# A change to a kernel

A Trainium2 kernel in Tile. Each change is traced through the code before it is run; then its result is given, and at the end why.

## The inputs

From the reference program:

~~~python
D_MODEL = 1024
BATCH = 1
SEQ = 512
DEPTH = 1
D_CONV = D_MODEL // 2
CONV_WIDTH = 31
GROUP_DIM = 64
N_HEADS = 8
N_KV_HEADS = 2
HEAD_DIM = 64
D_ATTN = N_HEADS * HEAD_DIM
D_KV = N_KV_HEADS * HEAD_DIM
WINDOW = 128
BLOCK = 128
D_IN = 2 * D_CONV + D_ATTN + 2 * D_KV
N_GROUPS = 4
EXPERTS_PER_GROUP = 8
N_EXPERTS = N_GROUPS * EXPERTS_PER_GROUP
TOP_K = 2
D_EXPERT = D_MODEL // 4
ALPHA = (2.0 * DEPTH) ** 0.25
BETA = (8.0 * DEPTH) ** -0.25
EPS = 1e-5
NEG_INF = -1e30
kernel_name = "hymba_conformer_swa_sink_hmoe_deepnorm_adaln"
_drawn_inputs = setup_inputs
def setup_inputs(seed: int = 0) -> dict:
    key = jax.random.key(seed)
    ks = jax.random.split(key, 32)
    L, D = DEPTH, D_MODEL
    nrm = lambda k, shp, s: jax.random.normal(k, shp, jnp.float32) * s
    col_scale = jnp.concatenate([
        jnp.full((2 * D_CONV,), BETA), jnp.ones((D_ATTN + D_KV,)), jnp.full((D_KV,), BETA)])
    return {
        "x": nrm(ks[0], (BATCH, SEQ, D), 1.0),
        "c": nrm(ks[1], (BATCH, D), 1.0),
        "w_ada": nrm(ks[2], (L, D, 6 * D), 0.5 * D ** -0.5),
        "b_ada": nrm(ks[3], (L, 6 * D), 0.02),
        "w_in": nrm(ks[4], (L, D, D_IN), D ** -0.5) * col_scale,
        "b_in": nrm(ks[5], (L, D_IN), 0.02),
        "conv_w": nrm(ks[6], (L, CONV_WIDTH, D_CONV), CONV_WIDTH ** -0.5),
        "conv_b": nrm(ks[7], (L, D_CONV), 0.02),
        "conv_ln_g": 1.0 + nrm(ks[8], (L, D_CONV), 0.02),
        "conv_ln_b": nrm(ks[9], (L, D_CONV), 0.02),
        "conv_out_g": 1.0 + nrm(ks[10], (L, D_CONV), 0.02),
        "sinks": nrm(ks[11], (L, N_HEADS), 0.5),
        "attn_out_g": 1.0 + nrm(ks[12], (L, D_ATTN), 0.02),
        "w_out": nrm(ks[13], (L, D_CONV + D_ATTN, D), (D_CONV + D_ATTN) ** -0.5 * BETA),
        "b_out": nrm(ks[14], (L, D), 0.02),
        "ln1_g": 1.0 + nrm(ks[15], (L, D), 0.02),
        "ln1_b": nrm(ks[16], (L, D), 0.02),
        "w_router_group": nrm(ks[17], (L, D, N_GROUPS), D ** -0.5),
        "b_router_group": nrm(ks[18], (L, N_GROUPS), 0.01),
        "w_router_expert": nrm(ks[19], (L, D, N_EXPERTS), D ** -0.5),
        "b_router_expert": nrm(ks[20], (L, N_EXPERTS), 0.01),
        "w_gate": nrm(ks[21], (L, N_EXPERTS, D, D_EXPERT), D ** -0.5 * BETA),
        "w_up": nrm(ks[22], (L, N_EXPERTS, D, D_EXPERT), D ** -0.5 * BETA),
        "w_down": nrm(ks[23], (L, N_EXPERTS, D_EXPERT, D), D_EXPERT ** -0.5 * BETA),
        "ln2_g": 1.0 + nrm(ks[24], (L, D), 0.02),
        "ln2_b": nrm(ks[25], (L, D), 0.02),
    }
def setup_inputs(seed=0):
    import zlib
    import numpy as np
    out = dict(_drawn_inputs(seed))
    spreads = {}
    factors = {'b_ada': 4.806,
     'b_in': 5.545,
     'conv_b': 7.882,
     'conv_ln_g': 8.0,
     'conv_ln_b': 8.0,
     'conv_out_g': 8.0,
     'sinks': 8.0,
     'attn_out_g': 8.0,
     'b_out': 8.0,
     'ln1_g': 2.848,
     'ln1_b': 2.85,
     'w_router_group': 4.556,
     'b_router_group': 8.0,
     'w_router_expert': 4.519,
     'b_router_expert': 8.0,
     'w_gate': 4.15,
     'w_up': 3.991,
     'w_down': 4.012,
     'ln2_g': 2.859,
     'ln2_b': 2.806}
    for name, (base, spread) in spreads.items():
        noise = np.random.default_rng([zlib.crc32(name.encode()), seed]).standard_normal(out[name].shape)
        drawn = base * np.exp(spread * noise) if base else spread * noise
        out[name] = __import__('jax').numpy.asarray(drawn.astype(out[name].dtype))
    for name, factor in factors.items():
        out[name] = (out[name] * factor).astype(out[name].dtype)
    return out
~~~

## The kernel

This version passes the check below. Parts that the changes do not touch are left out, as marked.

~~~python
from contextlib import ExitStack
import concourse.bass as bass
import concourse.tile as tile
from concourse import mybir
from concourse.masks import make_identity
from concourse._compat import with_exitstack
F32 = mybir.dt.float32
F32R = mybir.dt.float32r
BF = mybir.dt.bfloat16
F16 = mybir.dt.float16
I32 = mybir.dt.int32
U32 = mybir.dt.uint32
# ... lines 13 to 16 left out
P = 128
SEQ = 512
D = 1024
NB = 4
KD = 8
# ... lines 22 to 30 left out
def hymba_block(ctx, tc, x, c, w_ada, b_ada, w_in, b_in, conv_w, conv_b, conv_ln_g, conv_ln_b,
                conv_out_g, sinks, attn_out_g, w_out, b_out, ln1_g, ln1_b, w_rg, b_rg, w_re, b_re,
# ... lines 33 to 37 left out
    dbg = dbg or {}
    def pool(name, bufs=1, **kw):
        return ctx.enter_context(tc.tile_pool(name=name, bufs=bufs, **kw))
    cst = pool("cst")
    ringG = pool("ringG")
    grp = [ringG.tile([P, 8192], F32, name=f"grp{i}") for i in range(2)]
    dram = pool("dram", space=bass.MemoryType.DRAM)
    ps1 = ExitStack()
    ps = ps1.enter_context(tc.tile_pool(name="ps", bufs=1, space=bass.MemoryType.PSUM))
    mid = ExitStack()
    pm_ = mid.enter_context(tc.tile_pool(name="mid", bufs=1))
    p1 = ExitStack()
    ph = p1.enter_context(tc.tile_pool(name="ph", bufs=1, side="right"))
    pc1 = p1.enter_context(tc.tile_pool(name="cst1", bufs=1, side="right"))
    inp = ExitStack()
    pi = inp.enter_context(tc.tile_pool(name="inp", bufs=1, side="right"))
    def psA(name):
        return ps.tile([P, 512], F32, tag="A", name=name, bufs=4)
    def psB(name):
        return ps.tile([P, 512], F32, tag="B", name=name, bufs=2)
    def pstp(name):
        return ps.tile([P, 512], F32, tag="tp", name=name, bufs=2)
    def w4(name, dt=F32):
        return pr.tile([P, D], dt, tag="w4", name=name, bufs=4)
    def k2(name, dt=F32):
        return ph.tile([P, 512], dt, tag="k2", name=name, bufs=3)
    def bcast(ap, n):
        return bass.AP(tensor=ap.tensor, offset=ap.offset, ap=[[0, n]] + [list(a) for a in ap.ap])
    V, S, G = nc.vector, nc.scalar, nc.gpsimd
    class InOrder:
        def matmul(self, *a, **kw):
            return tc.keep_in_program_order(nc.tensor.matmul(*a, **kw))
        def transpose(self, *a, **kw):
            return tc.keep_in_program_order(nc.tensor.transpose(*a, **kw))
    T = InOrder()
    class Ring:
        def __init__(self, chunks):
            self.ck, self.n, self.todo, self.out, self.end = chunks, len(chunks), [], 0, 0
        def push(self, key, load):
            self.todo.append((key, load))
            self.pump()
        def pump(self):
            while self.todo and self.out < self.end + self.n:
                key, load = self.todo.pop(0)
                i = self.ck[self.out % self.n]
                ck[key] = grp[i // 4][:, i % 4 * 2048:(i % 4 + 1) * 2048]
                load(ck[key])
                self.out += 1
        def done(self, n=1):
            self.end += n
            self.pump()
    ck = {}
    RW, RS = Ring((0, 1, 2)), Ring((4, 5, 6, 3, 7))
    stc = k2("stc")[0:24, 0:P]
    stg = k2("stg")[0:64, 0:P]
    V.memset(stg, 0.0)
    xacc = pc1.tile([P, NB, D], F32, name="xacc")
# ... lines 95 to 120 left out
    cws = k2("cws")[0:TAPS, :]
    later_load(cws, conv_w[0])
    bm = pc1.tile([P, 2, 512], F32, tag="bm", name="bm")
    G.memset(bm, 0.0)
    for s in (1, 2):
        later_load(bm[0:P:32, s - 1, :], b_ada[s * 2048:(s + 1) * 2048].rearrange("(j n) -> j n", j=4))
    sinkb = pc1.tile([P, 8], F32, name="sinkb")
    later_load(sinkb, bcast(sinks[0], P))
    brb = pc1.tile([P, 40], F32, name="brb")
    V.memset(brb[:, 4:8], -3e38)
    later_load(brb[:, 0:4], bcast(b_rg[0], P))
    later_load(brb[:, 8:40], bcast(b_re[0], P))
    wr = pc1.tile([P, KD, 40], F32, name="wr")
# ... lines 134 to 136 left out
    l1g = pc1.tile([P, KD], F32, name="l1g")
    later_load(l1g, ln1_g[0].rearrange("(p k) -> p k", k=KD))
    l1b = pc1.tile([P, KD], F32, name="l1b")
    later_load(l1b, ln1_b[0].rearrange("(p k) -> p k", k=KD))
    def load_ada0(i, h):
        def go(t):
            src = w_ada[4 * h * P:4 * (h + 1) * P, 0:2048].rearrange("(kk p) (v q n) -> p kk v q n", kk=4, v=2, q=4)
            tv = t.rearrange("p (kk v n) -> p kk v n", kk=4, v=2)
            for kk in range(4):
                nc.sync.dma_start(tv[:, kk], src[:, kk, :, i, :])
# ... lines 147 to 149 left out
    def load_in(c0, c1=None):
        def go(t):
            tv = t.rearrange("p (k c) -> p k c", k=KD)
            if c1 is None:
                nc.sync.dma_start(tv, w_in[:, c0:c0 + 256].rearrange("(k p) c -> p k c", p=P))
            else:
                for s, c_ in enumerate((c0, c1)):
                    nc.sync.dma_start(tv[:, :, s * P:(s + 1) * P], w_in[:, c_:c_ + P].rearrange("(k p) c -> p k c", p=P))
# ... lines 158 to 160 left out
    def load_quarter(i):
        cs = slice(i * 256, (i + 1) * 256)
        def load_x():
            nc.sync.dma_start(xacc[:, :, cs], x[:, cs].rearrange("(b p) n -> p b n", p=P))
# ... lines 165 to 170 left out
        for g in range(2):
            tv = ck["u", g].rearrange("p (k c) -> p k c", k=KD)[:, 2 * i:2 * i + 2, :]
            nc.sync.dma_start(tv, w_in[cs, g * DC:g * DC + 256].rearrange("(k p) c -> p k c", p=P))
# ... lines 174 to 179 left out
    identb = pc1.tile([P, P], BF, name="identb")
    G.tensor_copy(identb, ident)
    sel = pc1.tile([P, 1], F32, name="sel")
    V.tensor_reduce(sel, ident[:, 0:P:32], axis=AX.X, op=ALU.add)
    bd = pc1.tile([P, P], F32, name="bd")
# ... lines 185 to 187 left out
    gsc = pc1.tile([P, 1], F32, name="gsc")
    V.memset(gsc, 1.0)
    V.memset(gsc[0:64, :], 1.0 / ALPHA)
    on512 = pc1.tile([P, P], F32, name="on512")
    V.memset(on512, 1.0 / DC)
    onesb = pc1.tile([P, P], BF, name="onesb")
    V.memset(onesb, 1.0)
    triu = pc1.tile([P, P], BF, name="triu")
    G.affine_select(out=triu, in_=onesb, pattern=[[1, P]], compare_op=ALU.is_gt, fill=0.0,
                    base=0, channel_multiplier=-1)
    maskf = k2("maskf")[:, 0:256]
    V.memset(maskf, 0.0)
    G.affine_select(out=maskf[:, 0:128], in_=maskf[:, 0:128], pattern=[[1, P]],
                    compare_op=ALU.is_gt, fill=BIGN, base=0, channel_multiplier=-1)
    G.affine_select(out=maskf[:, 128:256], in_=maskf[:, 128:256], pattern=[[-1, P]],
                    compare_op=ALU.is_ge, fill=BIGN, base=0, channel_multiplier=1)
    maskb = pc1.tile([P, 256], BF, name="maskb")
    G.tensor_copy(maskb, maskf)
    iota1 = cst.tile([P, 800], F16, name="iota1")
    G.iota(iota1, pattern=[[1, 800]], base=0, channel_multiplier=0, allow_small_or_imprecise_dtypes=True)
    iota0 = pc1.tile([P, 32], F32, name="iota0")
    G.iota(iota0, pattern=[[1, 32]], base=0, channel_multiplier=0, allow_small_or_imprecise_dtypes=True)
    epst = pc1.tile([P, 1], F32, name="epst")
# ... lines 211 to 213 left out
    s4 = pc1.tile([P, NB, 2, 4], F32, name="s4")
    for k in range(2):
        G.iota(s4[:, :, k, 0], pattern=[[P, NB]], base=1, channel_multiplier=1, allow_small_or_imprecise_dtypes=True)
    tp = pstp("tp_stc")
    T.transpose(tp[:, 0:24], stc, ident[0:24, 0:24])
    colc = pc1.tile([P, 24], F32, name="colc")
    V.tensor_copy(colc, tp[:, 0:24])
    sil = pc1.tile([P, KD], F32, name="sil")
    S.activation(sil, colc[:, 0:KD], AF.Sigmoid)
    V.tensor_mul(sil, sil, colc[:, 0:KD])
    crep = pc1.tile([P, KD, 32], F32, tag="crep", name="crep")
    V.tensor_copy(crep, sil[:, :, None].to_broadcast([P, KD, 32]))
    bsc1 = pc1.tile([P, KD], F32, name="bsc1")
    V.tensor_scalar(bsc1, colc[:, 16:24], 1.0, None, op0=ALU.add)
    col = pc1.tile([P, 64], F32, name="col")
    cw = pc1.tile([P, NB, 32], F32, name="cw")
# ... lines 230 to 240 left out
    xT = ph.tile([P, KD, SEQ], F32, tag="b16", name="xT", bufs=1)
    def x_t(k):
        tp = pstp("tp_x")
        for b in range(NB):
            T.transpose(tp[:, b * P:(b + 1) * P], xacc[:, b, k * P:(k + 1) * P], ident)
        (V.tensor_copy if k % 2 else S.copy)(xT[:, k, :], tp)
    def ada0(acc, i, h):
        t = ck["a0", i, h].rearrange("p (kk n) -> p kk n", kk=4)
# ... lines 249 to 252 left out
    sh1 = pc1.tile([P, KD], F32, name="sh1")
    sc1 = pc1.tile([P, KD], F32, name="sc1")
    def finish0(acc, i):
        ms = pi.tile([P, 512], F32, tag="ms0", name="ms0")
# ... lines 257 to 260 left out
        ks = slice(2 * i, 2 * i + 2)
        V.tensor_add(sc1[:, ks], pc[:, 2:4], bsc1[:, ks])
        V.tensor_add(sh1[:, ks], pc[:, 0:2], colc[:, 8 + 2 * i:10 + 2 * i])
    hh = pi.tile([P, KD, SEQ], F32R, name="hh")
    hl = pi.tile([P, KD, SEQ], F32R, name="hl")
    def h_hi(k):
        if k % 2:
            V.tensor_scalar(hh[:, k, :], xT[:, k, :], sc1[:, k:k + 1], sh1[:, k:k + 1], op0=ALU.mult, op1=ALU.add)
        else:
            S.activation(hh[:, k, :], xT[:, k, :], AF.Identity, bias=sh1[:, k:k + 1], scale=sc1[:, k:k + 1])
    def h_lo(k):
        V.tensor_scalar(xT[:, k, :], xT[:, k, :], sc1[:, k:k + 1], sh1[:, k:k + 1], op0=ALU.mult, op1=ALU.add)
# ... lines 273 to 276 left out
    vt = pm_.tile([P, NB, P], F32, name="vt")
    units = []
    def src_u(g, half):
        if g < 2:
            return lambda: [ck["u", half].rearrange("p (k c) -> p k c", k=KD)[:, :, g * P:(g + 1) * P]]
        return lambda: [ck["u", g].rearrange("p (k c) -> p k c", k=KD)[:, :, half * P:(half + 1) * P]]
    def src_q(j):
        return lambda: [ck["q", s].rearrange("p (k c) -> p k c", k=KD)[:, :, j * 64:(j + 1) * 64] for s in range(2)]
    def src_kv(half):
        return lambda: [ck["kv",].rearrange("p (k c) -> p k c", k=KD)[:, :, half * P:(half + 1) * P]]
    def split(u, a):
        srcs = units[u][1]()
        hi, lo = [pi.tile([P, 512], F32R, tag="w2", name=n, bufs=8).rearrange("p (k c) -> p k c", k=4)
                  for n in ("whi", "wlo")]
        w = P // len(srcs)
        for i, src in enumerate(srcs):
            cs = slice(i * w, (i + 1) * w)
# ... lines 294 to 299 left out
    def split4(u, i):
        src = units[u][1]()[0][:, 2 * i:2 * i + 2, :]
        t = pi.tile([P, 512], F32R, tag="w2", name="w4", bufs=8).rearrange("p (s k c) -> p s k c", s=2, k=2)
        S.activation(t[:, 0], src, AF.Copy)
        G.tensor_sub(t[:, 1], src, t[:, 0].bitcast(F32))
# ... lines 305 to 316 left out
    def conv_groups(gs):
        yac, yps, left = {}, {}, [NPT * len(gs)]
        def v(g, j):
            if j == 0:
                yac[g] = pstp("yac")
                V.tensor_scalar(yac[g], vp[:, g, 0:SEQ], cw[:, g, 0:1], C("cb", g), op0=ALU.mult, op1=ALU.add)
            else:
                V.scalar_tensor_tensor(yac[g], vp[:, g, j:j + SEQ], cw[:, g, j:j + 1], yac[g],
                                       op0=ALU.mult, op1=ALU.add)
        def p(g, j):
            left[0] -= 1
            if j == 1:
                yps[g] = pm_.tile([P, SEQ], F32, tag="yp", name="yp", bufs=2)
                S.activation(yps[g], vp[:, g, j:j + SEQ], AF.Copy, scale=cw[:, g, j:j + 1])
                return
            t = pm_.tile([P, SEQ], F32, tag="yt", name="yt", bufs=2)
            S.activation(t, vp[:, g, j:j + SEQ], AF.Copy, scale=cw[:, g, j:j + 1])
            G.tensor_tensor(yps[g], yps[g], t, op=ALU.add)
        def m(g):
            while left[0]:
                ptaps.pop(0)()
            V.tensor_tensor(y[:, g, :], yac[g], yps[g], op=ALU.add)
# ... lines 339 to 346 left out
    held = {}
    def post_ua(g, acc):
        held[g] = acc
    def post_ub(g, acc):
        sg = pm_.tile([P, 512], F32, tag="sg", name="sg", bufs=2)
        S.activation(sg, acc, AF.Sigmoid, bias=C("bu", 4 + g))
        V.scalar_tensor_tensor(vp[:, g, 30:], held[g], C("bu", g), sg, op0=ALU.add, op1=ALU.mult)
# ... lines 354 to 363 left out
    def post_v(acc):
        vT = pm_.tile([P, 512], F32, tag="sg", name="vT", bufs=2)
# ... lines 366 to 368 left out
    def v_t():
        tp = pstp("tp_v")
        for b in range(NB):
# ... lines 372 to 382 left out
    def later():
        for s in (1, 2):
            acc = psB(f"ada{s}")
            ms = bm[:, s - 1, :]
            for k in range(KD):
                t = ck["a", s, k]
# ... lines 389 to 393 left out
            if s == 1:
                V.scalar_tensor_tensor(ms, acc, gsc, ms, op0=ALU.mult, op1=ALU.add)
# ... lines 396 to 428 left out
    def warm(n):
        if n:
            T.matmul(pstp("warm")[:, 0:n], on512, bm[:, 0, 0:n], start=True, stop=True)
# ... lines 432 to 460 left out
    G.tensor_scalar(bm[0:64, 0, :], bm[0:64, 0, :], 1.0 / ALPHA, None, op0=ALU.mult)
    y = ph.tile([P, KD, SEQ], F32, tag="b16", name="y", bufs=1)
# ... lines 463 to 485 left out
    pr0 = rws.enter_context(tc.tile_pool(name="rows0", bufs=1, side="right", reuse_waits="tile"))
    row = {}
    att = ExitStack()
    pa_ = att.enter_context(tc.tile_pool(name="att", bufs=1, reuse_waits="tile"))
    def load_wo(o):
        def go(t):
            tv = t.rearrange("p (k c) -> p k c", k=2)
            if o < 2:
                nc.sync.dma_start(tv, w_out[o * 256:(o + 1) * 256, :].rearrange("(k p) c -> p k c", p=P))
            else:
                wv = w_out[512:1024, :].rearrange("(s j c) n -> s c j n", s=2, j=4)
                for s in range(2):
                    nc.sync.dma_start(tv[s * 64:(s + 1) * 64], wv[s][:, 2 * (o - 2):2 * (o - 1), :])
        return go
    for o in (2, 3, 0, 1):
        RS.push(("wo", o), load_wo(o))
# ... lines 502 to 504 left out
    def rstd(pm, nm, rt=None, bias=epst):
        if rt is None:
            rt = pa_.tile([P, 512], F32, tag="t2", name=nm, bufs=4)
        S.activation(rt, pm, AF.Ln, **({} if bias is None else {"bias": bias}))
        S.activation(rt, rt, AF.Exp, scale=-0.5)
        return rt
    sinkj = pc1.tile([P, 8], F32, name="sinkj")
    V.tensor_copy(sinkj.rearrange("p (h s j) -> p h s j", h=2, s=2), sinkb.rearrange("p (s h j) -> p h s j", s=2, h=2))
    st_ = {}
    def keys(b):
        k0 = 0 if b else 1
        return k0, slice((b - 1 + k0) * P, (b + 1) * P)
    def scores(b, h):
        k0, ks = keys(b)
        mb = maskb[:, None, k0 * P:].to_broadcast([P, 2, 256 - k0 * P])
# ... lines 520 to 522 left out
        for j in range(2):
            for s in range(2):
                r = slice(s * 64, (s + 1) * 64)
# ... lines 526 to 528 left out
    def maxima(b, h):
        k0 = keys(b)[0]
        if h == 0:
            st_[b, "ex"] = pa_.tile([P, 4, 2, 256], F32, tag="ex", name="ex", bufs=2)
            st_[b, "s"] = [pa_.tile([P, 8], F32, tag=n, name=n, bufs=3) for n in ("nm", "es", "rs")]
        nm, es, rs = st_[b, "s"]
        hs = slice(4 * h, 4 * h + 4)
        for s in range(2):
            V.tensor_reduce(nm[:, 4 * h + 2 * s:4 * h + 2 * s + 2], st_[b, h][s][:, :, k0 * P:], axis=AX.X, op=ALU.max)
        V.scalar_tensor_tensor(nm[:, hs], nm[:, hs], 0.125, sinkj[:, hs], op0=ALU.mult, op1=ALU.max)
        V.tensor_sub(es[:, hs], sinkj[:, hs], nm[:, hs])
        V.tensor_scalar(nm[:, hs], nm[:, hs], -1.0, None, op0=ALU.mult)
# ... lines 541 to 549 left out
    def denominators(b):
        nm, es, rs = st_[b, "s"]
        V.tensor_add(rs, rs, es)
        V.scalar_tensor_tensor(rs, rs, EPS, rs, op0=ALU.mult, op1=ALU.mult)
    def weights_t(b):
        k0 = keys(b)[0]
        ex = st_[b, "ex"]
        for kt in range(k0, 2):
            for s in range(2):
# ... lines 559 to 561 left out
                pT = pa_.tile([P, 512], F32, tag="pT", name="pT", bufs=4)
                (V.tensor_copy if s or b == 2 else S.copy)(pT, tp)
                st_[b, kt, s] = pT
    def values(b):
        k0 = keys(b)[0]
        po = psB("po")
        for kt in range(k0, 2):
            for s in range(2):
                T.matmul(po[s * 64:(s + 1) * 64, :], vt[:, b - 1 + kt, s * 64:(s + 1) * 64], st_[b, kt, s],
                         start=kt == k0, stop=kt == 1, tile_position=(0, s * 64))
        sq = pa_.tile([P, 512], F32, tag="t2", name="sqa", bufs=4)
        S.activation(sq, po, AF.Square)
        st_[b, "o"] = po, sq
    def att_rms(b, rt=None):
# ... lines 576 to 578 left out
        for j in range(4):
            for s in range(2):
                q = 4 * (j // 2) + 2 * s + j % 2
                T.matmul(pm[s * 64:(s + 1) * 64, j * P:(j + 1) * P], den[:, q:q + 1].to_broadcast([P, 64]), ident,
                         start=False, stop=j == 3, tile_position=(0, s * 64), skip_group_check=True)
        st_[b, "r"] = rstd(pm, "rta", rt, None)
    def att_out(b):
        po, rt = st_[b, "o"][0], st_[b, "r"]
        for j in range(4):
            js = slice(j * P, (j + 1) * P)
            V.scalar_tensor_tensor(yA[:, j, b * P:(b + 1) * P], po[:, js], C("ag", j), rt[:, js],
                                   op0=ALU.mult, op1=ALU.mult)
    cv = {}
    def conv_sum(src, eng):
        t = pa_.tile([P, 512], F32, tag="t2", name="cs", bufs=4)
        eng.tensor_tensor(t, src[:, 0, 0:512], src[:, 1, 0:512], op=ALU.add)
        for g in range(2, 4):
            eng.tensor_tensor(t, t, src[:, g, 0:512], op=ALU.add)
# ... lines 597 to 603 left out
    def conv_var():
        pv = pstp("lnv")
        for g in range(4):
            T.matmul(pv, on512, vp[:, g, 0:512], start=g == 0, stop=g == 3)
        cv["r"] = rstd(pv, "rc")
# ... lines 609 to 620 left out
    def conv_rms():
# ... lines 622 to 625 left out
        for g in range(4):
            rt = rstd(pms[g], "rtr")
            V.scalar_tensor_tensor(y[:, g, :], y[:, g, :], C("cog", g), rt, op0=ALU.mult, op1=ALU.mult)
# ... lines 629 to 636 left out
    side = [
        lambda: None,
        lambda: denominators(0),
        lambda: (conv_sum(y, G), step(2), weights_t(0), conv_mean(), conv_centre()),
# ... lines 641 to 644 left out
    for t in range(6):
# ... lines 646 to 650 left out
        if t == 0:
            row["g1"] = pr0.tile([P, D], F32, tag="rw", name="rg1")
            nc.sync.dma_start(row["g1"], bcast(flat[0, 0:1024], P))
# ... lines 654 to 656 left out
    sh2 = pc1.tile([P, KD], F32, name="sh2")
    sc2 = pc1.tile([P, KD], F32, name="sc2")
# ... lines 659 to 662 left out
    csb = pc1.tile([P, 40], F32, name="csb")
    V.tensor_scalar(sc2, sc2, 1.0, None, op0=ALU.add)
# ... lines 665 to 667 left out
    def router_rows():
        pl = pstp("tp_rb")
        for i, c_ in enumerate((Bc, Gc)):
            for k in range(KD):
                T.matmul(pl[0:1, i * 40:(i + 1) * 40], c_[:, k:k + 1], wr[:, k, :], start=k == 0, stop=k == KD - 1)
        rw2 = pc1.tile([1, 80], F32, name="rw2")
        V.tensor_scalar(rw2, pl[0:1, 0:80], float(DC), None, op0=ALU.mult)
        return rw2
    def router_bias(rw2):
        pl = pstp("tp_rc")
        T.matmul(pl[:, 0:80], on512[0:1, :], rw2, start=True, stop=True)
        V.tensor_add(brb, brb, pl[:, 0:40])
        V.tensor_copy(csb, pl[:, 40:80])
        V.tensor_mul(wr, wr, Gc[:, :, None].to_broadcast([P, KD, 40]))
    weights_t(2)
    denominators(2)
    att_rms(1)
    conv_squares2()
    values(2)
    att_out(1)
    rw2 = router_rows()
    conv_rms()
    router_bias(rw2)
# ... lines 691 to 704 stand in the diff
    W = {}
    loads = [(q, i) for q in range(8) for i in range(3)]
    nld = [0]
    def load_group(t, q, i, eng=None):
        eng = eng or nc.sync
        if i < 2:
            t = t.rearrange("p (j m k f) -> p j m (k f)", j=4, m=2, k=4)
            for m, w in enumerate((w_gate, w_up)):
                wv = w.rearrange("(j q) (p k) f -> q p j k f", q=8, k=KD)[q, :, :, 4 * i:4 * i + 4, :].rearrange("p j k f -> p j (k f)")
                for h in range(2):
                    eng.dma_start(t[:, 2 * h:2 * h + 2, m], wv[:, 2 * h:2 * h + 2])
            return t.rearrange("p j m (k f) -> p j m k f", k=4)
        t = t.rearrange("p (k j n) -> p k j n", k=2, j=4)
        wd = w_down.rearrange("(j q) (k p) n -> q k p j n", q=8, p=P)[q]
        for k in range(2):
            for h in range(2):
                eng.dma_start(t[:, k, 2 * h:2 * h + 2], wd[k, :, 2 * h:2 * h + 2])
        return t
    def emit_loads(upto):
        while nld[0] < min(upto, len(loads)):
            q, i = loads[nld[0]]
            W[q, i] = load_group(ring[nld[0] % NR], q, i)
            nld[0] += 1
    emit_loads(1)
    xhd = dram.tile([SEQ, D], F32, name="xhd")
    accd = dram.tile([SEQ, D], F32, name="accd")
    Aall = pc1.tile([P, NB, 32], BF, name="Aall")
    def small(nm, n, dt=F32):
        return pr.tile([P, n], dt, tag=f"s_{nm}{n}", name=nm, bufs=2 if nm in ("mv", "ve", "nmr", "st", "dd") else 1)
    sx = {}
    def oproj(b, hf, mids={}):
        if hf == 0:
            sx[b, "st"] = small("st", 12)
            sx[b, "xh"] = yst[0] if b == NB - 1 else pr.tile([P, D], F32, name=f"xh{b}")
        po = psA("po")
        for i, k in enumerate([4, 5, 6, 7, 0, 1, 2, 3]):
            if i in mids:
                mids[i]()
# ... lines 743 to 750 stand in the diff
        V.bn_aggr(mv, sx[b, "st"])
        ve = small("ve", 1)
        V.tensor_scalar(ve, mv[:, 1:2], EPS / ALPHA ** 2, None, op0=ALU.add)
        rst = small(f"rst{b}", 1)
        G.tensor_tensor(rst, ve, mhalf, op=ALU.pow)
        nmr = small("nmr", 1)
        V.scalar_tensor_tensor(nmr, mv[:, 0:1], -1.0, rst, op0=ALU.mult, op1=ALU.mult)
        lgb = small(f"lgb{b}", 40)
        V.scalar_tensor_tensor(lgb, csb, nmr, brb, op0=ALU.mult, op1=ALU.add)
        sx[b, "n"] = rst, nmr, lgb
    def normal(b):
        xh = sx[b, "xh"]
        S.activation(xh, xh, AF.Identity, bias=sx[b, "n"][1], scale=sx[b, "n"][0])
# ... lines 764 to 770 stand in the diff
        xh = sx[b, "xh"]
        if hf == 0:
            sx[b, "xhT"] = pr.tile([P, KD, P], F32, tag="xhT", name="xhT")
        tp = pstp("tp_h")
        for q in range(4):
            T.transpose(tp[:, q * P:(q + 1) * P], xh[:, (4 * hf + q) * P:(4 * hf + q + 1) * P], ident)
        S.copy(sx[b, "xhT"][:, 4 * hf:4 * hf + 4, :].rearrange("p k t -> p (k t)"), tp)
    def logits(b, ks=range(KD)):
        for k in ks:
            T.matmul(pls[:, b, :], sx[b, "xhT"][:, k, :], wr[:, k, :], start=k == 0, stop=k == KD - 1)
    rt_ = {}
    def choose(bs):
        n = len(bs)
        b0 = bs[0]
        lg = small("lg", 40 * n).rearrange("p (b c) -> p b c", b=n)
        for i, b in enumerate(bs):
            V.scalar_tensor_tensor(lg[:, i, :], pls[:, b, :], sx[b, "n"][0], sx[b, "n"][2], op0=ALU.mult, op1=ALU.add)
        g8 = small("g8", 8 * n).rearrange("p (b c) -> p b c", b=n)
        gi = small("gi", 8 * n, U32).rearrange("p (b c) -> p b c", b=n)
        for i in range(n):
            V.max(out=g8[:, i, :], in_=lg[:, i, 0:8])
        for i in range(n):
            V.max_index(gi[:, i, :], g8[:, i, :], lg[:, i, 0:8])
# ... lines 794 to 796 left out
        V.tensor_tensor(om, iota0[:, None, 0:4].to_broadcast([P, n, 4]), gf[:, :, None].to_broadcast([P, n, 4]),
                        op=ALU.not_equal)
        em = small("em", 32 * n).rearrange("p (b c) -> p b c", b=n)
        for i in range(n):
            V.scalar_tensor_tensor(em[:, i, :].rearrange("p (g e) -> p g e", g=4),
                                   om[:, i, :, None].to_broadcast([P, 4, 8]), BIGN,
                                   lg[:, i, 8:40].rearrange("p (g e) -> p g e", g=4), op0=ALU.mult, op1=ALU.add)
# ... lines 804 to 809 left out
        ef = small("ef", 2 * n)
        V.tensor_copy(ef.rearrange("p (b k) -> p b k", b=n), ei[:, :, 0:2])
        E = Eall[:, 2 * b0:2 * (b0 + n), :]
        V.tensor_tensor(E, iota0[:, None, :].to_broadcast([P, 2 * n, 32]), ef[:, :, None].to_broadcast([P, 2 * n, 32]),
                        op=ALU.is_equal)
        Ev = E.rearrange("p (b k) e -> p b k e", k=2)
        V.tensor_add(Aall[:, b0:b0 + n, :], Ev[:, :, 0, :], Ev[:, :, 1, :])
        dd = small("dd", 6 * n).rearrange("p (b c) -> p b c", b=n)
        V.tensor_sub(dd[:, :, 0:4], lg[:, :, 0:4], g8[:, :, 0:1].to_broadcast([P, n, 4]))
        V.tensor_sub(dd[:, :, 4:6], e8[:, :, 0:2], e8[:, :, 0:1].to_broadcast([P, n, 2]))
        rt_[b0] = dd
    def exps(b):
        S.activation(rt_[b], rt_[b], AF.Exp)
    def rank(bs):
        for b in bs:
            T.matmul(prk[:, b, :], triu, Aall[:, b, :], start=True, stop=b == 0, skip_group_check=True)
            for bb in range(b):
                T.matmul(prk[:, b, :], onesb, Aall[:, bb, :], start=False, stop=bb == b - 1, skip_group_check=True)
    def first_slots(bs):
        n = len(bs)
        b0 = bs[0]
        E = Eall[:, 2 * b0:2 * (b0 + n), :]
        Ev = E.rearrange("p (b k) e -> p b k e", k=2)
        rk = rkall[:, 2 * b0:2 * (b0 + n)]
        rt = k2("rt")[:, 0:64 * n].rearrange("p (b k e) -> p b k e", b=n, k=2)
        V.tensor_mul(rt, Ev, prk[:, b0:b0 + n, None, :].to_broadcast([P, n, 2, 32]))
        V.tensor_reduce(rk, rt.rearrange("p b k e -> p (b k) e"), axis=AX.X, op=ALU.add)
        R = R32[:, 2 * b0:2 * (b0 + n), :]
        V.tensor_tensor(R, iota0[:, None, :].to_broadcast([P, 2 * n, 32]), rk[:, :, None].to_broadcast([P, 2 * n, 32]),
                        op=ALU.is_equal)
        Lt = Ltok[:, 2 * b0:2 * (b0 + n), :]
        V.tensor_tensor(Lt, E, s4[:, b0:b0 + n, :, 0].rearrange("p b k -> p (b k)")[:, :, None]
                        .to_broadcast([P, 2 * n, 32]), op=ALU.mult)
    def slots0(bs):
        for b in bs:
            for k in range(2):
                c = 2 * b + k
                for j in range(4):
                    T.matmul(psl[j * 32:(j + 1) * 32, 0:8], R32[:, c, :], Ltok[:, c, 8 * j:8 * j + 8],
                             start=c == 0, stop=c == 7, tile_position=(0, j * 32), skip_group_check=True)
    def gates(bs):
        n = len(bs)
        b0 = bs[0]
        dd = rt_[b0]
        gs = small("gs", n)
        V.tensor_reduce(gs, dd[:, :, 0:4], axis=AX.X, op=ALU.add)
        es = small("es", n)
        V.tensor_reduce(es, dd[:, :, 4:6], axis=AX.X, op=ALU.add)
        V.tensor_mul(es, es, gs)
        V.reciprocal(es, es)
        w2 = s4[:, b0:b0 + n, :, 3]
        V.tensor_mul(w2, dd[:, :, 4:6], es[:, :, None].to_broadcast([P, n, 2]))
        V.tensor_copy(s4[:, b0:b0 + n, :, 1].bitcast(F32R), w2)
        V.tensor_sub(s4[:, b0:b0 + n, :, 2], w2, s4[:, b0:b0 + n, :, 1])
    def tables(b):
        L = pr.tile([P, 2, 32], F32, tag="L", name="L", bufs=2)
        V.tensor_tensor(L, Eall[:, 2 * b:2 * b + 2, :], s4[:, b, :, 3:4].to_broadcast([P, 2, 32]), op=ALU.mult)
        def products():
            for k in range(2):
                c = 2 * b + k
                for j in range(4):
                    T.matmul(psl[j * 32:(j + 1) * 32, 8:16], R32[:, c, :], L[:, k, 8 * j:8 * j + 8],
                             start=False, stop=c == 7, tile_position=(0, j * 32), skip_group_check=True)
        return products
    def first_rows(bs):
        n = len(bs)
        cs = slice(2 * bs[0], 2 * (bs[0] + n))
        if n > 2:
            first_rows(bs[:2])
            return first_rows(bs[2:])
        o2 = k2("o2")[:, 0:256 * n].rearrange("p (c j r) -> p c j r", j=4, r=32)
        V.tensor_tensor(o2, Eall[:, cs, :].rearrange("p c (j q) -> p c j q", q=8)[:, :, :, 0:1].to_broadcast([P, 2 * n, 4, 32]),
                        R32[:, cs, None, :].to_broadcast([P, 2 * n, 4, 32]), op=ALU.mult)
        ov = o2.rearrange("p (b k) j r -> p b k (j r)", k=2)
        V.tensor_add(OH[:, bs[0]:bs[0] + n, :], ov[:, :, 0, :], ov[:, :, 1, :])
    def gather0(b, ks=range(KD)):
        for k in ks:
            T.matmul(xg0[k // 4][:, (k % 4) * P:(k % 4 + 1) * P], sx[b, "xh"][:, k * P:(k + 1) * P], OH[:, b, :],
                     start=b == 0 and k % 4 == 0, stop=b == NB - 1, skip_group_check=True)
    rtt = pc1.tile([P, D], F32, tag="bm", name="rtt")
    OH = rtt[:, 0:512].rearrange("p (b s) -> p b s", b=NB)
    Eall = rtt[:, 512:768].rearrange("p (c e) -> p c e", e=32)
    R32 = rtt[:, 768:1024].rearrange("p (c e) -> p c e", e=32)
# ... lines 893 to 898 stand in the diff
    pcn = psm[:, 128:160]
    pls = psm[:, 192:352].rearrange("p (b c) -> p b c", b=NB)
    scores_maxima(6)
    exponentials(3, 0)
    oproj(0, 1, {4: lambda: transposed(0, 0)})
    scores_maxima(7)
    exponentials(3, 1)
    moments(0)
    denominators(3)
    done = {}
    def tabs(b):
        if b >= 0:
# ... lines 911 to 916 stand in the diff
        oproj(b, 0, {3: lambda: (transposed(b - 1, 1), weights_t(3) if b == 1 else None, residual1(0) if b == 2 else None),
                     6: lambda: (logits(b - 1), normal(b - 1), residual1(b - 1) if b > 1 else None)})
        if b == 1:
            values(3)
        choose([b - 1])
        exps(b - 1)
        oproj(b, 1, {1: lambda: tabs(b - 2), 4: lambda: transposed(b, 0), 6: lambda: (
            rank([b - 1]), first_slots([b - 1]), first_rows([b - 1]), logits(b, range(4)) if b == NB - 1 else None)})
        if b == 1:
            att_rms(3)
            att_out(3)
            att.close()
            mid.close()
            ringB = pool("ringB", reuse_waits="tile")
            ring.append(ringB.tile([P, 8192], F32, name="grpB"))
            xgb = ringB.tile([P, D], F32, name="xgb")
            xgx = [ringB.tile([P, D], F32, name=f"xgx{i}") for i in range(2)]
            lbr = xgx[1]
            yst = [ringB.tile([P, D], F32, name=f"ys{i}") for i in range(2)]
            nc.sync.dma_start(lbr, bcast(ln1_b[0], P))
            nc.sync.dma_start(yst[1], bcast(ln1_g[0], P))
            emit_loads(2)
            psl = psA("psl")[:, 0:32]
            for t in (xgb, xgx[0]):
                G.memset(t, 0.0)
        moments(b)
    def spread(pb, r, n):
        for j in range(4):
            i = 8 * r + 4 * n + j
            T.matmul(pb[:, j * P:(j + 1) * P], ident[0:16, i:i + 1].to_broadcast([16, P]), rws4, start=j == 0, stop=j == 3,
                     skip_group_check=True)
        return pb
    xg0 = [psA("xg0"), psA("xg1")]
    gather0(0, range(4))
    transposed(3, 1)
    gather0(0, range(4, KD))
    logits(3, range(4, KD))
    ring.append(grp[1])
    emit_loads(3)
    normal(3)
    choose([3])
    pbs = [spread(pstp("pb"), 0, n) for n in range(2)]
    gather0(1)
    gather0(2, range(4))
    rank([3])
    gather0(2, range(4, KD))
    exps(3)
    S.preload_act_table_set("silu_and_others")
    first_slots([3])
    first_rows([3])
    gates([2])
    Eq = k2("Eq")[:, 0:64].rearrange("p (c q) -> p c q", c=8)
    V.tensor_reduce(Eq, Eall.rearrange("p c (j q) -> p c q j", j=4), axis=AX.X, op=ALU.add)
    gather0(3)
    xt0 = cst.tile([P, KD, P], F32, name="xt0")
    for k in range(KD):
        src = xg0[k // 4][:, (k % 4) * P:(k % 4 + 1) * P]
        if k < 4:
            V.tensor_scalar(xt0[:, k, :], src, Gc[:, k:k + 1], Bc[:, k:k + 1], op0=ALU.mult, op1=ALU.add)
        else:
            S.activation(xt0[:, k, :], src, AF.Identity, bias=Bc[:, k:k + 1], scale=Gc[:, k:k + 1])
    g2r = cst.tile([P, D], F32, name="g2r")
    for n in range(2):
        S.activation(g2r[:, n * 512:(n + 1) * 512], pbs[n], AF.Copy, scale=1.0 / ALPHA)
    done[2] = tables(2)
    gates([3])
    done[3] = tables(3)
    Lq = cst.tile([P, 8, 4, 8], F32R, name="Lq")
    V.tensor_tensor(Lq, Eq[:, :, None, :].to_broadcast([P, 8, 4, 8]),
                    s4.rearrange("p b k a -> p (b k) a")[:, :, :, None].to_broadcast([P, 8, 4, 8]), op=ALU.mult)
    gu0 = psA("gu0")
    def gate_up0(ks):
        for k in ks:
            for j in range(4):
                T.matmul(gu0[j * 32:(j + 1) * 32, :], xt0[:, k, j * 32:(j + 1) * 32], W[0, k // 4][:, j, :, k % 4, :],
# ... lines 992 to 995 left out
    for b in range(NB):
        T.matmul(pcn, onesb, Aall[:, b, :], start=b == 0, stop=b == NB - 1, skip_group_check=True)
    gate_up0(range(2, KD))
    NS = 8 + 8 * NU
    tk = cst.tile([P, NS], F32, name="tk")
    gt = cst.tile([P, NS], F32, name="gt")
    idx = cst.tile([P, NS], I32, name="idx")
    ixf = cst.tile([P, NS], F32, name="ixf")
    def index(c0, c1):
        cs = slice(c0, c1)
        ix = ixf[:, 0:c1 - c0]
        V.tensor_scalar(ix, tk[:, cs], 0.0, NOSLOT, op0=ALU.is_equal, op1=ALU.mult)
        V.scalar_tensor_tensor(tk[:, cs], tk[:, cs], -1.0, ix, op0=ALU.add, op1=ALU.add)
        V.tensor_copy(idx[:, cs], tk[:, cs])
    V.tensor_copy(tk[:, 0:8], psl[:, 0:8])
    index(0, 8)
    kf = cst.tile([P, 32], F32, name="kf")
    V.tensor_scalar(kf, pcn, 32.5, None, op0=ALU.is_gt)
    for lim in (160.5, 288.5, 416.5):
        V.scalar_tensor_tensor(kf, pcn, lim, kf, op0=ALU.is_gt, op1=ALU.add)
    X = cst.tile([P, 5, 8], F32, name="X")
    V.memset(X[:, 0, :], 0.0)
    for j in range(4):
        V.tensor_add(X[:, j + 1, :], X[:, j, :], kf[:, 8 * j:8 * j + 8])
    xe_ = k2("xe")[:, 0:256].rearrange("p (c e) -> p c e", c=8)
    V.tensor_mul(xe_, Eall, X[:, 0:4, :].rearrange("p j q -> p (j q)")[:, None, :].to_broadcast([P, 8, 32]))
    rq = cst.tile([P, 8], F32, name="rq")
    V.tensor_reduce(rq, xe_, axis=AX.X, op=ALU.add)
    V.scalar_tensor_tensor(rq, rkall, 31.5, rq, op0=ALU.is_gt, op1=ALU.mult)
    V.scalar_tensor_tensor(rq, rq, 128.0, rkall, op0=ALU.mult, op1=ALU.add)
    rws.close()
    p1.close()
    ringC = pool("ringC", side="right", reuse_waits="tile")
    ring += [ringC.tile([P, 8192], F32, name=f"grpC{i}") for i in range(2)]
    assert len(ring) == NR
    mo = pool("mo", side="right", reuse_waits="tile")
    emit_loads(NR)
    def gather(col, t):
        G.indirect_dma_start(out=t, out_offset=None, in_=xhd,
                             in_offset=bass.IndirectOffsetOnAxis(ap=idx[:, col:col + 1], axis=0),
                             bounds_check=SEQ - 1, oob_is_err=False)
    def scatter(col, t):
        G.indirect_dma_start(out=accd, out_offset=bass.IndirectOffsetOnAxis(ap=idx[:, col:col + 1], axis=0),
                             in_=t, in_offset=None, bounds_check=SEQ - 1, oob_is_err=False, compute_op=ALU.add)
    gather(1, xgb)
    def ab(name):
        return mo.tile([P, FE], F32, tag="ab", name=name, bufs=3)
    py0 = [psA("py0") for n in range(2)]
    def unit_table(c, pt, g0, n, R):
        V.tensor_scalar(R[:, 0:n * P], iota1[:, 32 + g0 * P:32 + (g0 + n) * P], rq[:, c:c + 1], None, op0=ALU.is_equal)
        T.matmul(pt, Lq[:, c].rearrange("p a q -> p (a q)"), R[:, 0:n * P], start=c == 0, stop=c == 7, skip_group_check=True)
    def unit_slots(tab, pt, px, g0, n):
# ... lines 1048 to 1050 left out
        pv = px.rearrange("p (g a q) -> p g a q", a=4, q=8)
        cs = slice(8 + 8 * g0, 8 + 8 * (g0 + n))
        V.tensor_copy(tk[:, cs].rearrange("p (g q) -> p g q", q=8), pv[:, :, 0, :])
        index(cs.start, cs.stop)
        gv = gt[:, cs].rearrange("p (g q) -> p g q", q=8)
        V.tensor_copy(gv, pv[:, :, 1, :])
        V.tensor_add(gv, gv, pv[:, :, 2, :])
    ptab = psB("ptab")[0:32, 0:2 * P]
    Rt = mo.tile([P, D], F32, tag="xtx", name="Rt", bufs=2).bitcast(F32R).rearrange("p (i n) -> p i n", i=4)
# ... lines 1060 to 1068 left out
    G.tensor_tensor(yst[1].rearrange("t (p k) -> t p k", k=KD), sx[NB - 1, "xh"].rearrange("t (k p) -> t p k", p=P),
                    yst[1].rearrange("t (p k) -> t p k", k=KD), op=ALU.mult)
    G.tensor_tensor(yst[1], yst[1], lbr, op=ALU.add)
    nc.sync.dma_start(accd[SEQ - P:SEQ, :], yst[1])
# ... lines 1073 to 1089 left out
    V.tensor_tensor(l3.rearrange("p (g j q) -> p g j q", g=NU, j=3), X[:, None, 1:4, :].to_broadcast([P, NU, 3, 8]),
                    iota1[:, 0:NU, None, None].to_broadcast([P, NU, 3, 8]), op=ALU.is_le)
    V.tensor_reduce(lf[:, 8:56].rearrange("p (g q) -> p g q", q=8), l3.rearrange("p (g j q) -> p g q j", g=NU, j=3),
                    axis=AX.X, op=ALU.add)
# ... lines 1094 to 1098 left out
    def to_xt(xg, ps_, xt):
        for hf in range(2):
            tp = ps_("tp_g")
            for q in range(4):
                T.transpose(tp[:, q * P:(q + 1) * P], xg[:, (4 * hf + q) * P:(4 * hf + q + 1) * P], ident)
            for q in range(4):
                k = 4 * hf + q
                if hf:
                    S.activation(xt[:, k, :], tp[:, q * P:(q + 1) * P], AF.Identity, bias=Bc[:, k:k + 1],
                                 scale=Gc[:, k:k + 1])
                else:
                    V.tensor_scalar(xt[:, k, :], tp[:, q * P:(q + 1) * P], Gc[:, k:k + 1], Bc[:, k:k + 1],
                                    op0=ALU.mult, op1=ALU.add)
        return xt
    def unit_xt(xg, ps_):
        return to_xt(xg, ps_, mo.tile([P, D], F32, tag="xtx", name="xtx", bufs=2).rearrange("p (k n) -> p k n", k=KD))
    nys = [1]
    def scaled(pys, gate, ys=None):
        if ys is None:
            nys[0] += 1
            ys = yst[nys[0] % 2]
        for n in range(2):
            fs = slice(n * 512, (n + 1) * 512)
            V.scalar_tensor_tensor(ys[:, fs], pys[n], gate, g2r[:, fs], op0=ALU.mult, op1=ALU.mult)
# ... lines 1123 to 1130 left out
    def psR(name):
        return pe.tile([P, 512], F32, tag="r", name=name, bufs=7)
    def act(gu):
        a = ab("ab")
        for h in range(2):
            hs = slice(h * P, (h + 1) * P)
# ... lines 1137 to 1140 left out
        at = mo.tile([P, 2, P], F32, tag=tag, name=tag)
# ... lines 1142 to 1156 left out
        at = act_t(a, "at")
# ... lines 1158 to 1163 left out
    def rest():
        def w(q, i):
            if (q, i) not in got:
                got[q, i] = load_group(ring[(4, 0, 4)[i]], q, i, G)
# ... lines 1168 to 1208 left out
    for q in range(8):
# ... lines 1210 to 1234 left out
        if last:
            downs(q, u)
            accv = ring[0][:, 0:4096].rearrange("p (b n) -> p b n", b=NB)
            ln2r = ring[4][:, 0:2 * D].rearrange("p (i n) -> p i n", i=2)
            for b in range(NB):
                nc.sync.dma_start(accv[:, b, :], accd[b * P:(b + 1) * P, :])
            for i, src in enumerate((ln2_g[0], ln2_b[0])):
                nc.sync.dma_start(ln2r[:, i, :], bcast(src, P))
# ... lines 1243 to 1259 left out
    def f_add(b, n):
        fs = slice(n * 512, (n + 1) * 512)
        G.tensor_tensor(accv[:, b, fs], accv[:, b, fs], ln2r[:, 1, fs], op=ALU.add)
        nc.sync.dma_start(out[b * P:(b + 1) * P, fs], accv[:, b, fs])
# ... lines 1264 to 1270 left out
    for b in range(NB):
        if b < NB - 1:
# ... lines 1273 to 1279 left out
        V.tensor_scalar(ve, mv[:, 1:2], EPS / ALPHA ** 2, None, op0=ALU.add)
        rst = f_small(1)
        G.tensor_tensor(rst, ve, mhalf, op=ALU.pow)
        t = accv[:, b, :]
        for n in range(2):
            fs = slice(n * 512, (n + 1) * 512)
            V.scalar_tensor_tensor(t[:, fs], pcs[b][n], mv[:, 0:1], ln2r[:, 0, fs], op0=ALU.subtract, op1=ALU.mult)
        if b < NB - 1:
            for n in range(2):
                fs = slice(n * 512, (n + 1) * 512)
                S.activation(t[:, fs], t[:, fs], AF.Copy, scale=rst)
                f_add(b, n)
        else:
            for n in range(2):
                fs = slice(n * 512, (n + 1) * 512)
                V.scalar_tensor_tensor(t[:, fs], t[:, fs], rst, ln2r[:, 1, fs], op0=ALU.mult, op1=ALU.add)
                nc.sync.dma_start(out[b * P:(b + 1) * P, fs], t[:, fs])
# ... lines 1297 to 1305 left out
_INS = ['x', 'c', 'w_ada', 'b_ada', 'w_in', 'b_in', 'conv_w', 'conv_b', 'conv_ln_g', 'conv_ln_b',
        'conv_out_g', 'sinks', 'attn_out_g', 'w_out', 'b_out', 'ln1_g', 'ln1_b', 'w_router_group',
# ... lines 1308 to 1326 left out
~~~

## The check

Each version is built for the chip and then run in the instruction-level simulator with its race detector on. The run must end, and the outputs must be finite and agree with the reference within bounds. A version can fail by a data race, a semaphore race, a deadlock, NaN or inf, wrong values, a read of memory that it has not written, or a refusal by the build. The simulator fills memory that was never written with NaN and refuses most reads of bytes that still belong to an earlier tile. Tile gives a tile its slot at its first write; tiles of one tag take their slots in the order in which the code first writes them, while other ready work may be reordered; a deadlock over slots is found when the kernel is built.

## Change 1, to the kernel above

~~~diff
--- before.py
+++ after.py
@@ -691,14 +691,14 @@
     att_rms(2)
     row["bo"] = pc1.tile([P, D], F32, tag="bm", name="rbo")
     nc.sync.dma_start(row["bo"], bcast(b_out[0], P))
-    for o in (2, 3, 0, 1):
-        t = ck["wo", o].rearrange("p (k n) -> p k n", k=2)
-        G.tensor_tensor(t, t, row["g1"][:, None, :].to_broadcast([P, 2, D]), op=ALU.mult)
-    G.tensor_tensor(row["bo"], row["bo"], row["g1"], op=ALU.mult)
-    for b in range(NB):
-        G.tensor_tensor(xacc[:, b, :], xacc[:, b, :], row["bo"], op=ALU.add)
-    row["lg"] = pr0.tile([P, D], F32, tag="rw", name="rlg")
-    nc.sync.dma_start(row["lg"], bcast(ln1_g[0], P))
+    for n in range(2):
+        fs = slice(n * 512, (n + 1) * 512)
+        G.tensor_tensor(row["bo"][:, fs], row["bo"][:, fs], row["g1"][:, fs], op=ALU.mult)
+    def biased(b):
+        for n in range(2):
+            fs = slice(n * 512, (n + 1) * 512)
+            G.tensor_tensor(xacc[:, b, fs], xacc[:, b, fs], row["bo"][:, fs], op=ALU.add)
+    biased(0)
     wo = [ck["wo", i // 2][:, (i % 2) * D:(i % 2 + 1) * D].rearrange("p (c k) -> p c k", k=KD) for i in range(KD)]
     pr = rws.enter_context(tc.tile_pool(name="rows", bufs=1, side="right", reuse_waits="tile"))
     ring = [grp[0]]
@@ -743,8 +743,10 @@
             T.matmul(po.rearrange("t (c k) -> t c k", k=4), y[:, k, b * P:(b + 1) * P], wo[k][:, :, 4 * hf:4 * hf + 4],
                      start=i == 0, stop=i == KD - 1)
         xv = sx[b, "xh"].rearrange("t (k p) -> t p k", p=P)[:, :, 4 * hf:4 * hf + 4]
+        pv = po.rearrange("t (c k) -> t c k", k=4)
+        V.tensor_tensor(pv, pv, row["g1"].rearrange("t (p k) -> t p k", k=KD)[:, :, 4 * hf:4 * hf + 4], op=ALU.mult)
         tv = xacc[:, b, :].rearrange("t (p k) -> t p k", k=KD)[:, :, 4 * hf:4 * hf + 4]
-        V.tensor_tensor(xv, po.rearrange("t (c k) -> t c k", k=4), tv, op=ALU.add)
+        V.tensor_tensor(xv, pv, tv, op=ALU.add)
         V.bn_stats(sx[b, "st"][:, hf * 6:(hf + 1) * 6], sx[b, "xh"][:, hf * 512:(hf + 1) * 512])
     def moments(b):
         mv = small("mv", 2)
@@ -764,7 +766,7 @@
         nc.sync.dma_start(xhd[b * P:(b + 1) * P, :], xh)
     def residual1(b):
         xh, tv = sx[b, "xh"].rearrange("t (k p) -> t p k", p=P), xacc[:, b, :].rearrange("t (p k) -> t p k", k=KD)
-        G.tensor_tensor(tv, xh, row["lg"].rearrange("t (p k) -> t p k", k=KD), op=ALU.mult)
+        G.tensor_tensor(tv, xh, yst[1].rearrange("t (p k) -> t p k", k=KD), op=ALU.mult)
         G.tensor_tensor(xacc[:, b, :], xacc[:, b, :], lbr, op=ALU.add)
         nc.sync.dma_start(accd[b * P:(b + 1) * P, :], xacc[:, b, :])
     def transposed(b, hf):
@@ -893,6 +895,7 @@
     Ltok = pc1.tile([P, KD, 32], F32, tag="crep", name="Ltok")
     rkall = pr.tile([P, 2 * NB], F32, name="rkall")
     oproj(0, 0)
+    biased(1)
     att_out(2)
     psm = psB("psm")
     prk = psm[:, 0:128].rearrange("p (b e) -> p b e", b=NB)
@@ -911,6 +914,8 @@
             slots0([b])
             done[b]()
     for b in range(1, NB):
+        if b < NB - 1:
+            biased(b + 1)
         if b > 1:
             gates([b - 2])
             done[b - 2] = tables(b - 2)
~~~

### Trace

1. Hunks in order.
 - Hunk 1: removes the in-place scaling of the four `ck["wo", o]` chunks by `row["g1"]`, the whole-row bias adds, and the tile `rlg` (pool `rows0`, tag `rw`) with its DMA. It scales `row["bo"]` in two 512-column halves, defines `biased(b)` and calls `biased(0)`.
 - Hunk 2: in `oproj`, VectorE multiplies `po` (PSUM tag `A`, [128, 512] F32, one bank) in place by a strided view of `row["g1"]`, then adds `xacc`.
 - Hunk 3: `residual1` reads `yst[1]` instead of `row["lg"]`.
 - Hunk 4: `biased(1)` after `oproj(0, 0)`.
 - Hunk 5: `biased(b + 1)` at the head of the loop for b = 1 and 2.

2. Coverage of the bias. `biased(0)` precedes `oproj(0, 0)`. `biased(1)` precedes the loop, so it precedes `oproj(1, 0)`. Trip b=1 issues `biased(2)`, trip b=2 issues `biased(3)`, and trip b=3 issues none because 3 < 3 is false. Every `xacc[:, b, :]` therefore gets one addition, on both halves 0:512 and 512:1024, traced before `oproj(b, 0)` reads it. `residual1(b)` overwrites `xacc[:, b, :]` only later: b=0 and 1 in trip 2, b=2 in trip 3. Tile tracks the G write before the V read. Nothing is added twice.

3. Algebra and columns. The old result was the sum over k of y times (wo · g1), plus x, plus bo · g1. The new one is (sum of y · wo) · g1 plus the same terms. The rows of `wo` are contraction rows, and `g1` varies along D only, so it factors out. `wo` is viewed as `(c k)` with k=8, so `wo[k][:, :, 4hf:4hf+4]` gives columns D = 8c + kk. The `g1` view `"t (p k) -> t p k"` sliced 4hf:4hf+4 gives the same 8p + kk. Shapes are [128, 128, 4] for `pv`, `g1`, `tv` and `xv`. Rounding changes only at fp32 level.

4. Legality of the in-place PSUM multiply. The Trainium skill's PSUM page lets VectorE read PSUM and write 4-byte dtypes there, with at most one tensor input from PSUM. `pv` is the only PSUM input; `g1` is in SBUF. The second op has `pv` in PSUM and `tv` in SBUF. The output is F32. Input and output use the same pattern, so each element is read before its own replacement. The V write comes after `stop` at i=7, and no later matmul accumulates into that tile. The bank's next owner starts with `start=True`, so stale bits do not matter. The two V ops are read-after-write on one engine, which the skill says needs a semaphore; both are traced on the same `po`, so Tile places it.

5. Life of `g1`. It is written by `nc.sync.dma_start(row["g1"], ...)` at t=0. It was formerly displaced by `rlg` in the single `rw` slot. With `rlg` gone, no printed line writes another `rw` tile, and `rws.close()` comes after `oproj(3, 1)`. The bytes stay `g1` for every read, and no space is added.

6. Removed waits on `wo`. The matmuls formerly waited for G's in-place multiply; now they wait directly on the DMAs into the chunk tile. `emit_loads(1)` writes `grp[0]`, and was already traced before the matmuls that read `wo`. The chunk positions depend on left-out push counts, but the change moves neither those pushes nor the `wo` views, so the contents at the matmuls differ only by the missing factor. `ring.append(grp[1])` follows all `oproj` calls, and its load waits on those matmuls as readers.

7. `yst[1]` as the ln1 gain. It is created at trip b=1, after `oproj(1, 1)`, and filled by `nc.sync.dma_start(yst[1], bcast(ln1_g[0], P))`. The first `residual1` call is in trip 2, so both the name and the bytes exist. The last tile's `xh` is `yst[0]`, not `yst[1]`. `yst[1]` is next rewritten by `G.tensor_tensor(yst[1].rearrange(...)...)` after the loop, behind `residual1(2)` in trip 3. `residual1(0)`, (1) and (2) all see `ln1_g`, the same row `rlg` held.

8. The `bm` tag, one slot: `bm`, then `rbo`, then `rtt`. `rtt` is first written at `V.tensor_tensor(E, ...)` in `choose([0])`, trip 1, since `Eall = rtt[:, 512:768]`. `biased(2)` is traced before that. `biased(3)` is traced at trip 2, after it, yet reads `row["bo"]`. Does the slot hand-over deadlock? `rbo` is released only after all accessors, `biased(3)` among them. So the write of `E` waits for `biased(3)`.

9. What does `biased(3)` itself wait for? It reads `row["bo"]`, ready after the two G multiplies, and reads and writes `xacc[:, 3, :]`, bytes 12288 to 16383 of each row of `xacc`. Earlier traced accesses of `xacc` are the x load and transposes, `biased(0..2)` and the `oproj(0)` and `oproj(1)` reads of blocks 0 and 1, bytes 0 to 8191. None overlaps block 3 except the x load and transposes. It takes no new slot and is not a tensor instruction held by `keep_in_program_order`.

10. Neighbours on G before `biased(3)`. `moments(1)` has a G `pow` that needs `oproj(1, 1)`. That runs `rank([0])` at mid 6, which needs `Aall` from `choose([0])`, which is blocked. Strict trace order on G and on PE would close a cycle: E → `biased(3)` → `pow` of moments(1) → `rank([0])` → E. No printed line pins G, however: the blocked `pow` is not ready, while `biased(3)` is ready as soon as `bo` is scaled, so the scheduler issues it first. On that footing the `xgb` memsets, also on G, likewise do not stand before a ready instruction. The emitted order is then `biased(3)` early on G, and V's `E` write waits for its increment. No cycle remains.

11. Could `rtt` data corrupt `bo`, or the reverse? The hand-over waits for the release, so `E` lands after the last read of `bo`. If Tile compared `xacc` accesses by whole tile, `biased(3)` would also wait on `oproj(1, 1)` and close a cycle. The code's quarter loads and per-block adds show slices in use but do not settle that granularity. This stays the residual risk.

12. Weighing. Values, legality, lifetimes of `g1` and `yst[1]`, and bias coverage all hold. The riskiest new access is the read of `row["bo"]` in `biased(3)`, past the first write of `rtt`. It is closed by the independence of `G.tensor_tensor(xacc[:, b, fs], xacc[:, b, fs], row["bo"][:, fs], op=ALU.add)` from anything behind `choose([0])`. The forecast is a pass, with a slot deadlock at build as the main alternative.

Verdict before the run: it passes the check (chance of passing: 70 in 100).

### Result

The version deadlocked.

~~~text
DeadlockException: Deadlock detected!
Tile rtt_1616 (needed by I-1796, InstTensorTensor from kernel.py::815) is waiting for a slot of tag 'bm' of pool 'cst1' (bufs=1); all of that tag's slots are held by rbo_1600.
If the tiles on a line above must be live at the same time, raise bufs= for their tag or give some of them another tag.
  line 1328, in kernel: with tile.TileContext(nc, **TCK) as tc:
~~~

## Trying a fix

Steps 8 and 10 raise this hand-over and step 10 dismisses it. The message says that `rtt_1616`, needed by I-1796 at line 815, waits for the single slot of tag `bm`, still held by `rbo_1600`. Line 815 is the write of `E` in `choose`, first reached in trip b=1. The new `biased(b + 1)` at the loop head gives `rbo` its last readers in trip b=2, when it calls `biased(3)`, after `choose([0])`. The slot's release thus depends on work traced behind the write that needs it. The message does not say which instruction holds `biased(3)` back. A repair must trace every reader of `rbo` before `choose([0])`. Moving only `biased(3)` forward does that without a second [128, 1024] tile.

~~~diff
--- before.py
+++ after.py
@@ -915,6 +915,7 @@
             done[b]()
     for b in range(1, NB):
-        if b < NB - 1:
-            biased(b + 1)
+        if b == 1:
+            for bb in range(2, NB):
+                biased(bb)
         if b > 1:
             gates([b - 2])
~~~

`biased(2)` and `biased(3)` now both stand at the head of trip b=1, before `oproj(1, 0)` and `choose([0])`. Every reader of `rbo` precedes the first write of `rtt`, so its release needs nothing behind that write. Each block of `xacc` is still biased once, before its own `oproj`. No space is added. The remaining risk is a fault that the build stopped short of, in the PSUM multiply, the longer life of `g1` or `yst[1]`; the traced lifetimes make that less likely. Chance of passing: 87 in 100.

The patched version passed the check.

The run confirms that the slot deadlock over `bm` is gone and that the whole version passes; it does not show which edge held `biased(3)` back, and the patched version was not run on a chip. The patch cures the fault. It gives up one trip of delay for `biased(3)`. "A repair must trace every reader" is too strong: a separate slot for `rbo` would part the tiles too, space permitting.

## Why change 1 failed

In a one-slot tag the slot passes to the next tile at that tile's first write, and only once every accessor of the old tile is done. So in a one-slot tag the last read of the old tile has to be free of anything that needs that write. The rule is Tile's slot allocation, which is settled when the kernel is built. In the first kernel all four bias adds stood before `rtt` was first written, so the sharing was safe. Which edge kept `biased(3)` from being hoisted is not shown.

On a chip. The build stops while the instructions are being ordered, so no program exists and nothing reaches a chip.

The trace in hindsight. Step 8 found the right pair and the right late reader. Step 10 then wrote out a cycle and dismissed it with "the scheduler issues it first". That took "may be reordered" as a promise that ready work behind a blocked instruction is always pulled ahead. The check grants reordering only as a possibility.

Step 9's byte ranges are right, but they support independence only if `xacc` is tracked by range, which step 11 admitted was unsettled. Step 12 nevertheless closed the risk with that independence. The printed order was enough to make a deadlock a real possibility. The patched version changes only that order and passes, so the checks of bias coverage, column order and `yst[1]` in steps 2, 3 and 7 hold.

To carry over. When a change delays reads of a tile in a one-slot tag, compare the last read as written with the first write of the tag's next tile. If the read comes later, do not count on the scheduler to hoist it past work that depends on that write.
